# A change to a kernel

A Trainium2 kernel in Tile. Each change is traced through the code before it is run; then its result is given, and at the end why.

## The inputs

From the reference program:

~~~python
D_MODEL = 1024
BATCH = 1
SEQ = 2048
DEPTH = 1
N_Q_HEADS = 16
N_KV_HEADS = 2
HEAD_DIM = 64
Q_GROUP = N_Q_HEADS // N_KV_HEADS
ATTN_WIDTH = N_Q_HEADS * HEAD_DIM
KV_WIDTH = N_KV_HEADS * HEAD_DIM
WINDOW = 128
BLOCK = 128
NEG_INF = -1e30
NUM_BUCKETS = 32
MAX_DISTANCE = 128
POOL_WINDOWS = (2, 4, 8, 16)
N_POOL_GROUPS = 4
POOL_WIDTH = D_MODEL
POOL_GROUP_WIDTH = POOL_WIDTH // N_POOL_GROUPS
DEEPNORM_ALPHA = (2 * DEPTH) ** 0.25
DEEPNORM_BETA = (8 * DEPTH) ** -0.25
LN_EPS = 1e-5
SPLITS = (ATTN_WIDTH, KV_WIDTH, KV_WIDTH, ATTN_WIDTH, POOL_WIDTH, POOL_WIDTH, D_MODEL, D_MODEL)
IN_WIDTH = sum(SPLITS)
kernel_name = "hybrid_swa_sink_pool_deepnorm_adaln"
_drawn_inputs = setup_inputs
def setup_inputs(seed: int = 0) -> dict:
    key = jax.random.key(seed)
    ks = jax.random.split(key, 16)
    f32 = jnp.float32
    n = lambda k, shape: jax.random.normal(k, shape, f32)
    return {
        "x": n(ks[0], (BATCH, SEQ, D_MODEL)),
        "c": n(ks[1], (BATCH, D_MODEL)),
        "rel_bias": 0.5 * n(ks[2], (NUM_BUCKETS, N_Q_HEADS)),
        "w_ada": 0.1 * D_MODEL ** -0.5 * n(ks[3], (DEPTH, D_MODEL, 3 * D_MODEL)),
        "b_ada": 0.01 * n(ks[4], (DEPTH, 3 * D_MODEL)),
        "w_in": D_MODEL ** -0.5 * n(ks[5], (DEPTH, D_MODEL, IN_WIDTH)),
        "sinks": n(ks[6], (DEPTH, N_Q_HEADS)),
        "w_pool_mix": POOL_GROUP_WIDTH ** -0.5 * n(ks[7], (DEPTH, N_POOL_GROUPS, POOL_GROUP_WIDTH, POOL_GROUP_WIDTH)),
        "pool_scale": 1.0 + 0.1 * n(ks[8], (DEPTH, POOL_WIDTH)),
        "w_attn_proj": DEEPNORM_BETA * ATTN_WIDTH ** -0.5 * n(ks[9], (DEPTH, ATTN_WIDTH, D_MODEL)),
        "w_pool_proj": DEEPNORM_BETA * POOL_WIDTH ** -0.5 * n(ks[10], (DEPTH, POOL_WIDTH, D_MODEL)),
        "w_out": DEEPNORM_BETA * D_MODEL ** -0.5 * n(ks[11], (DEPTH, D_MODEL, D_MODEL)),
        "ln_gain": 1.0 + 0.02 * n(ks[12], (DEPTH, D_MODEL)),
        "ln_bias": 0.02 * n(ks[13], (DEPTH, D_MODEL)),
    }
def setup_inputs(seed=0):
    import zlib
    import numpy as np
    out = dict(_drawn_inputs(seed))
    spreads = {}
    factors = {'c': 4.439,
     'rel_bias': 8.0,
     'w_ada': 4.447,
     'b_ada': 8.0,
     'sinks': 8.0,
     'pool_scale': 7.063,
     'w_attn_proj': 3.191,
     'ln_gain': 2.89,
     'ln_bias': 2.747}
    for name, (base, spread) in spreads.items():
        noise = np.random.default_rng([zlib.crc32(name.encode()), seed]).standard_normal(out[name].shape)
        drawn = base * np.exp(spread * noise) if base else spread * noise
        out[name] = __import__('jax').numpy.asarray(drawn.astype(out[name].dtype))
    for name, factor in factors.items():
        out[name] = (out[name] * factor).astype(out[name].dtype)
    return out
~~~

## The kernel

This version passes the check below. Parts that the changes do not touch are left out, as marked.

~~~python
import math
from contextlib import ExitStack
from itertools import cycle
import numpy as np
import concourse.bass as bass
import concourse.tile as tile
from concourse import mybir
from concourse.masks import make_identity
from concourse._compat import with_exitstack
F32 = mybir.dt.float32
F32R = mybir.dt.float32r
AF = mybir.ActivationFunctionType
ALU = mybir.AluOpType
PSUM = bass.MemoryType.PSUM
DRAM = bass.MemoryType.DRAM
P = 128
D = 1024
S = 2048
KT = D // P
CH = 512
NCH = S // CH
NB = CH // P
HEADS = 16
HD = 64
# ... lines 25 to 30 left out
POOL_W = (2, 4, 8, 16)
# ... lines 32 to 70 left out
):
    nc = tc.nc
    pe, act, dve, pool, sp = (Ordered(tc, e) for e in (nc.tensor, nc.scalar, nc.vector, nc.gpsimd, nc.sync))
    dp = ctx.enter_context(tc.tile_pool(name="dp", bufs=1, space=DRAM))
    cp = ctx.enter_context(tc.tile_pool(name="cp", bufs=1))
    ps = ctx.enter_context(tc.tile_pool(name="ps", bufs=1, space=PSUM))
    wp = ctx.enter_context(tc.tile_pool(name="wp", bufs=1))
# ... lines 78 to 80 left out
    sets = {n: set_tile(n) for n in ("B11", "T1", "B21")}
    ident = cp.tile([P, P], F32, name="ident")
    mod = cp.tile([P, 24], F32, name="mod")
# ... lines 84 to 86 left out
    fix = cp.tile([P, 4, 16], F32, name="fix")
    mhalf = cp.tile([P, 1], F32, name="mhalf")
    warm = cp.tile([P, 1], F32, name="warm")
    wmix_d = dp.tile([KT, P, KT, P], F32, name="wmix_d")
    e_d = dp.tile([HEADS, ET], F32, name="e_d")
    e_rep = dp.tile([P, HEADS, ET], F32, name="e_rep")
    gate_d = dp.tile([KT, P], F32, name="gate_d")
    def set_store(name):
        return {n: dp.tile([2, P, 2, CH], F32, name=f"{name}_{n}") for n in set_names}
    u1_d = set_store("u1")
    wo_d = set_store("wo")
    ain_d = [set_store(f"ain{s}") for s in range(2)]
    pin_d = [set_store(f"pin{s}") for s in range(2)]
    gates_d = {n: dp.tile([2, KT, 2, P, CH], F32, name=f"{n}_d") for n in ("ag", "pg", "ma", "mp")}
    q_d = dp.tile([2, KT, 2, 2, P, CH], F32, name="q_d")
# ... lines 102 to 107 stand in the diff
    def cols2(t, n):
        return t[:, n * D : (n + 1) * D]
    def as32(ap):
        return ap.bitcast(F32)
    def low(engine, dst, src, hi):
        engine.tensor_tensor(dst, src, as32(hi), ALU.subtract)
    def mm(*args, **kw):
        pe.matmul(*args, **kw)
    def mm3(acc, whi, wlo, uhi, ulo, start, stop, **kw):
        mm(acc, whi, uhi, start=start, stop=False, **kw)
# ... lines 118 to 124 stand in the diff
    class Pools:
        def __init__(self, name, **bufs):
            self.name, self.bufs, self.turns = name, bufs, {}
            self.n = 0
# ... lines 129 to 134 stand in the diff
        def weights(self):
            return wp.tile([P, 4, CH], F32, tag="W", bufs=2, name="W")
        def last(self, own):
            return (self.t if own else wp).tile([P, CH], F32, tag="A22", bufs=2, name="A22")
        def split(self):
            return wp.tile([P, D], F32R, tag="wset", bufs=4, name="w_set")
        def turn_of(self, ring):
            return next(self.turns[ring]) if ring in self.turns else None
        def spare(self, dt=F32):
            room = self.turn_of("spare")
            if room is not None:
                return room
            return self.t.tile([P, D], dt, tag="spare", bufs=self.bufs["spare"], name="spare")
        def own(self, name="x", dt=F32, tag="x"):
# ... lines 149 to 157 stand in the diff
        a, d = eng
        t = sets[name]
        a.copy(t[:, i, 0, :], src)
        low(d, t[:, i, 1, :], src, t[:, i, 0, :])
    def put(store, name, i, src):
        sp.dma_start(store[name][i // 2, :, i % 2, :], src)
    def sums_to(ph, store, i, load, work):
# ... lines 165 to 167 left out
        def fetch():
            b.extend((ph.spare(), ph.spare()))
            b.reverse()
            for r in (1, 0):
                load(b[r], r)
        def sub(out, a, c):
            return lambda: pool.tensor_tensor(x(*out), x(*a), x(*c), ALU.subtract)
        todo = [(0, fetch), (2, lambda: work(b[0], 0)), (2.5, lambda: work(b[1], 1))]
# ... lines 176 to 181 left out
        for at, name, z in (
            (3.2, "B11", (0, 0)), (3.4, "B21", (1, 0)), (3.5, "B22", (1, 1)),
            (6.5, "T1", (0, 1)), (7.5, "T2", (1, 1)), (8.5, "T4", (1, 0)), (9, "T3", (0, 0)),
        ):
            todo.append((at, lambda name=name, z=z: put(store, name, i, x(*z))))
        return sorted(todo, key=lambda t: t[0])
    class Quad:
        def __init__(self, srcs, consume):
            self.srcs, self.consume = srcs, consume
        def load_w(self, ph, q=nc.sync, a12=True):
# ... lines 192 to 197 left out
        def load_last(self, ph, own, q=nc.sync):
            self.a22 = ph.last(own)
            q.dma_start(self.a22, self.srcs[1][:, CH:])
        def load(self, ph, own, q=nc.sync, a12=True):
# ... lines 202 to 215 left out
        def late(self, e=nc.gpsimd):
            x = self.w
            e.tensor_tensor(x[:, 3, :], x[:, 3, :], x[:, 1, :], ALU.subtract)
        def first(self):
            return self.w[:, 0:2]
        def second(self):
            return self.w[:, 1::2]
        def third(self):
            return self.w[:, 2:4]
    def halves(hi, lo):
        return [(hi[:, x * CH : (x + 1) * CH], lo[:, x * CH : (x + 1) * CH]) for x in range(2)]
    def by_two(t):
        return t.rearrange("p (a c) -> p a c", a=2)
    def pair_split(ph, raw, a=nc.scalar, d=nc.vector):
        hi, lo = ph.split(), ph.split()
        a.copy(by_two(hi), raw)
        low(d, by_two(lo), raw, by_two(hi))
        return halves(hi, lo)
    def half_split(ph, raw, a=nc.scalar, d=nc.vector):
        s = ph.split()
        hi, lo = s[:, 0:CH], s[:, CH:]
# ... lines 237 to 243 stand in the diff
            cols = slice(i * P, (i + 1) * P)
            mm3(
                acc,
                hi[:, cols],
                lo[:, cols],
                t[:, i, 0, :],
                t[:, i, 1, :],
                first and i == 0,
# ... lines 252 to 264 stand in the diff
        st = []
# ... lines 266 to 272 stand in the diff
                q.late()
                product(c, w[1], "T2")
            else:
                nc.vector.tensor_tensor(c, c, copy[0], ALU.add)
                nc.scalar.copy(p5, b)
            tick()
            nc.vector.tensor_tensor(b, c, p5, ALU.add)
            if not copy:
                product(a, w[0], "B21")
            tick()
            q.consume(ph, 0, 0, a)
            st.append((q, b, c, p5))
# ... lines 285 to 312 left out
    now, due = [0], []
    def defer(ticks, f):
        due.append((now[0] + ticks, len(due), f))
    def run_due(every=False):
        while due and (every or any(d[0] <= now[0] for d in due)):
            d = min(due, key=lambda d: d[:2])
            due.remove(d)
            d[2]()
    def ring(ph, groups, opened, hooks, nxt, after):
        pos = [0, 0]
        def tick():
            for f in hooks.get((pos[0], pos[1]), ()):
                f()
            for f in hooks.get((pos[0] - len(groups), pos[1]), ()):
                f()
            pos[1] += 1
            now[0] += 1
            run_due()
        for gi, grp in enumerate(groups):
            pos[:] = [gi, 0]
            own = gi % 2 == 0 and gi + 1 < len(groups)
            back(ph, grp, opened, (groups + [nxt])[gi + 1], own, tick)
            if gi + 1 < len(groups):
                opened = [front(ph, q, tick) for q in groups[gi + 1]]
# ... lines 337 to 363 stand in the diff
            hi, lo = ph.split(), ph.split()
# ... lines 365 to 378 stand in the diff
                z = seq[i + 2]
                defer(1, lambda z=z: z.load_w(ph, sp))
                defer(2, lambda z=z: z.load_last(ph, False, sp))
                defer(5, lambda z=z: z.sum1(pool))
            tick()
            more = i + 1 < len(quads)
# ... lines 385 to 401 stand in the diff
            gi, at = 0, int(start + offset)
            while gi + 1 < len(sizes) and at >= sizes[gi]:
                at -= sizes[gi]
                gi += 1
            assert at < sizes[gi]
            hooks.setdefault((gi, at), []).append(f)
    TURNS = (
        ("B11", 0, 3), ("T1", 1, 5), ("T2", 3, 7), ("B21", 4, 9), ("T3", 7, 11), ("B22", 8, 13), ("T4", 10, 16),
    )
    def turn_sets(store):
        todo = []
        def raw(name, half):
# ... lines 414 to 418 left out
        for name, at, then in TURNS:
# ... lines 420 to 427 left out
    def kv_quad(s):
        def keep_k(ph, t, src):
            hi, lo = ph.c("k_hi", F32R), ph.c("k_lo", F32R)
            nc.scalar.copy(hi, src)
            low(nc.vector, lo, src, hi)
            defer(2, lambda: [sp.dma_start(cols(k_d[s, :, n, :], t), as32(x)) for n, x in enumerate((hi, lo))])
        def turn_v(ph, t, vt):
            vtp = bank(("pt", "pv")[t]).rearrange("p (b a d) -> p b a d", b=NB, a=2)
            for b in range(NB):
                pe.transpose(vtp[:, b].rearrange("p a d -> p (a d)"), vt[:, b * P : (b + 1) * P], ident)
            hi, lo = (ph.c(n, F32R).rearrange("p (b a d) -> p b a d", b=NB, a=2) for n in ("v_hi", "v_lo"))
            nc.scalar.copy(hi, vtp)
            low(nc.vector, lo, vtp, hi)
            to = v_d[s, :, NB * t : NB * (t + 1)]
            defer(2, lambda: [sp.dma_start(to[:, :, :, n * HD : (n + 1) * HD], as32(x)) for n, x in enumerate((hi, lo))])
        def consume(ph, mi, t, src):
            if mi == 0:
                keep_k(ph, t, src)
# ... lines 446 to 452 stand in the diff
            hi, lo = ph.c("q_hi", F32R), ph.c("q_lo", F32R)
            on["act"].activation(hi, src, AF.Copy, scale=-0.125)
            on["dve"].scalar_tensor_tensor(lo, src, -0.125, as32(hi), ALU.mult, ALU.subtract)
            defer(2, lambda: [sp.dma_start(q_d[s, m + mi, t, n], as32(x)) for n, x in enumerate((hi, lo))])
        return Quad((win[TQ + m], win[TQ + m + 1]), consume)
    def gate_quad(s, name, base, m, full):
        def consume(ph, mi, t, src):
            g = ph.c("sig")
            on["act"].activation(g, src, AF.Tanh, scale=0.5)
            if full:
                on["dve"].scalar_tensor_tensor(g, g, 1.0, src, ALU.add, ALU.mult)
            defer(2, lambda: sp.dma_start(gates_d[name][s, m + mi, t], g))
# ... lines 465 to 472 left out
        return ph.t.tile([P, D], F32, tag=f"wide{i}", bufs=1, name=f"wide{i}")
# ... lines 474 to 517 left out
        for at, f in ((1, sums), (2, squares), (3, power), (4, scale), (6, store)):
# ... lines 519 to 521 left out
    def last_norm(row, z):
        st, mv, rs = (carry[:, row - 13, a:b] for a, b in ((0, 12), (12, 14), (14, 15)))
# ... lines 524 to 546 left out
    def bias_rows():
# ... lines 548 to 552 left out
        for b in range(BUCKETS):
# ... lines 554 to 556 left out
            lo_t, hi_t = 255 - int(ds[-1]), 255 - int(ds[0])
            n = hi_t - lo_t + 1
            assert n == len(ds)
            pool.tensor_scalar(
                et[:, lo_t : hi_t + 1], rel[:, b : b + 1].to_broadcast([HEADS, n]), -1.0, None, ALU.mult
            )
# ... lines 563 to 569 stand in the diff
        kvt, qts, bts = {}, {}, {}
        Es, Ls, pts, xs, pvs, outs, ags, kept = {}, {}, {}, {}, {}, {}, {}, {}
        def load_k(kv):
            k = kvt["k"] = tp.tile([P, 2, P + D], F32R, tag="kk", bufs=1, name="kk")
            mine = slice(kv * HD, (kv + 1) * HD)
            for half in range(2):
                at = slice(half * HD, (half + 1) * HD)
                if s:
                    sp.dma_start(as32(k[at, :, 0:P]), k_d[0, mine, :, D - P :])
                sp.dma_start(as32(k[at, :, P:]), k_d[s, mine])
        def load_v(kv):
            v = kvt["v"] = tp.tile([P, 2 * NB + 1, P], F32R, tag="vv", bufs=1, name="vv")
            if s:
                sp.dma_start(as32(v[:, 0]), v_d[0, :, 2 * NB - 1, kv])
            sp.dma_start(as32(v[:, 1:]), v_d[s, :, :, kv])
        def load_q(h):
# ... lines 586 to 599 stand in the diff
            if n < N:
                j = n // U
                Ls[n] = tp.tile([P, 2, 257], F32, tag="L", bufs=3, name="L")
                pool.tensor_copy(Ls[n][:, :, 256], nsink[:, 2 * j : 2 * j + 2])
        def k0_of(n):
            return P if s == 0 and n % U == 0 else 0
        def values(n):
            k0 = k0_of(n)
            pv = pvs[n] = bank("pv")[:, 0 : 2 * P].rearrange("p (h q) -> p h q", h=2)
            pair = xs.pop(n)
            todo = [(hf, x) for hf in range(k0 // P, 2) for x in pair]
            for i, (hf, x) in enumerate(todo):
                mm(pv, kvt["v"][:, n % U + hf, :], x[:, hf], start=i == 0, stop=i == len(todo) - 1)
        def scores(n):
            k0, b, q = k0_of(n), n % U, qts[n // 2]
            lg = bank("lg").rearrange("p (h k) -> p h k", h=2)
            at = n % 2 * P
            for h in range(2):
                for hl in range(2):
                    mm(
                        lg[:, h, k0:],
                        q[:, h, at : at + P],
                        kvt["k"][:, hl, b * P + k0 : (b + 2) * P],
                        start=h == 0 and hl == 0,
                        stop=hl == 1,
                        skip_group_check=True,
                    )
            return lg
        def transposes(n):
            L = Ls.pop(n)
            pt = ps.tile([P, 2, 2, P], F32, tag="pt", bufs=1, name="pt")
            for hf in range(k0_of(n) // P, 2):
                for h in range(2):
                    pe.transpose(pt[:, hf, h, :], L[:, h, hf * P : (hf + 1) * P], ident)
            return pt
        def finish(j, t):
            x, gate = outs[j, t], ags.pop((j, t))
            i, half = j // 2, j % 2
            pool.tensor_tensor(x, x, gate, ALU.mult)
            if (half, t) == (0, 1):
                b11 = outs[j, 0]
                pool.tensor_tensor(x, x, b11, ALU.subtract)
            if (half, t) != (1, 1):
                name = {(0, 0): "B11", (0, 1): "T1", (1, 0): "B21"}[half, t]
                defer(1, lambda: put(ain_d[s], name, i, x))
                return
            b11, t1, b21 = (outs.pop(z) for z in ((j - 1, 0), (j - 1, 1), (j, 0)))
            outs.pop((j, 1))
            pool.tensor_tensor(t1, x, t1, ALU.subtract)
            pool.tensor_tensor(b11, t1, b11, ALU.subtract)
            pool.tensor_tensor(b21, b21, t1, ALU.subtract)
# ... lines 651 to 675 stand in the diff
                nm = tp.tile([P, 2], F32, tag="nm", bufs=3, name="nm")
                sm = tp.tile([P, 2], F32, tag="sm", bufs=3, name="sm")
                for h in range(2):
                    dve.tensor_tensor_reduce(
                        L[:, h, e0:256],
                        lg[:, h, e0:],
                        bts[j][:, h, e0:],
                        1.0,
                        nsink[:, 2 * j + h : 2 * j + h + 1],
                        ALU.add,
# ... lines 686 to 688 left out
                    act.activation(
                        L[:, h, e0:257],
                        L[:, h, e0:257],
                        AF.Exp,
                        bias=nm[:, h : h + 1],
                        scale=-1.0,
# ... lines 695 to 700 stand in the diff
                if bb == 0:
                    outs[jj, tt] = tp.tile([P, CH], F32, tag="st", bufs=5, name="st")
                if bb == 1:
                    ags[jj, tt] = tp.tile([P, CH], F32, tag="ag", bufs=1, name="ag")
                    sp.dma_start(ags[jj, tt], gates_d["ag"][s, jj, tt])
                for h in range(2):
                    dve.tensor_tensor(
# ... lines 708 to 794 stand in the diff
        nc.vector.memset(fix[:, g, :], 1.0)
        for i in range(w - 1):
            nc.vector.memset(fix[:, g, i : i + 1], w / (i + 1.0))
    nc.scalar.activation(warm, mhalf, AF.Exp)
    rooms = {}
    def fold_parts(ph, g):
        m, r, w = [], [], []
        def fetch():
            for half in range(2):
                r.append(ph.spare())
                sp.dma_start(r[-1], wpt[g, half])
        def fetch_mix():
            sp.dma_start(rooms["w"][:, 2 * D :], mix[g])
        def split(half):
            if half == 0:
                m.extend(ph.own(n, F32R) for n in ("mhi", "mlo"))
                raw = rooms["w"][:, 2 * D :]
                act.copy(m[0], raw)
                low(dve, m[1], raw, m[0])
            w[:] = (cols2(rooms["k"], n) for n in range(2))
            act.copy(w[0], r[half])
            low(dve, w[1], r[half], w[0])
        accs = []
        def fold(half):
            mhi, mlo = m
            hi, lo = w
            for i in range(0, 4, 2):
                acc = bank("pt" if i else "pv").rearrange("p (e c) -> p e c", e=2)
                accs.append((4 * half + i, acc))
                for e in range(2):
                    for ct in range(2):
                        a0 = ct * CH + (i + e) * P
                        cols = slice(ct * 256, (ct + 1) * 256)
                        mm3(acc[:, e], hi[:, a0 : a0 + P], lo[:, a0 : a0 + P], mhi[:, cols], mlo[:, cols], ct == 0, ct == 1)
        def keep():
            for k, acc in accs:
                st = ph.c("st").rearrange("p (m e d) -> p m e d", m=2, e=2)
                act.copy(st.rearrange("p m e d -> p e m d"), acc.rearrange("p e (m d) -> p e m d", m=2))
                dst = wmix_d[2 * g : 2 * g + 2, :, k : k + 2, :].rearrange("m p k d -> p m k d")
                pool.dma_start(dst, st)
            accs.clear()
        return (
            (0, fetch),
            (2, fetch_mix),
            (4, lambda: split(0)),
            (5, lambda: fold(0)),
            (6, lambda: (keep(), split(1))),
            (7, lambda: fold(1)),
# ... lines 843 to 849 stand in the diff
            wa.append(ph.turn_of("extra"))
            sp.dma_start(wa[0], wada[m])
        def work():
            dve.tensor_tensor_reduce(
                wa[0], wa[0], cb, 1.0, mod[:, m : m + 1], ALU.mult, ALU.add, mod[:, m : m + 1]
            )
        return (0, fetch), (3, work)
    def chunk_quads(s):
        def gates(name, base, full):
            return {m: gate_quad(s, name, base, m, full) for m in range(0, KT, 2)}
        q = {m: q_quad(s, m) for m in range(0, KT, 2)}
# ... lines 861 to 869 stand in the diff
        sg = ph.t.tile([P, KT], F32, tag="sg", bufs=1, name="sg")
        cb = ph.t.tile([P, D], F32, tag="cb", bufs=1, name="cb")
        big = ph.t.tile([P, 2 * D], F32, tag="big", bufs=1, name="head_big")
        more_big = ph.t.tile([P, 2 * D + CH], F32, tag="big2", bufs=1, name="head_big2")
        small = ph.t.tile([P, 2 * D], F32, tag="small", bufs=1, name="head_small")
        early = [cp.tile([P, 4 * D], F32, tag=f"set_{n}", name=f"head_{n}") for n in ("T4", "T3", "B22")]
        places = [cols2(t, i) for t in early for i in range(4)] + [cols2(t, i) for t in (big, more_big) for i in range(2)]
        ws = [places[2 * k : 2 * k + 2] for k in range(KT)]
        late = [small[:, i * D : (i + 1) * D] for i in range(2)]
        sp.dma_start(ct, ccol)
        sp.dma_start(cb, c.partition_broadcast(P))
        act.dma_start(mod, bada)
# ... lines 882 to 884 left out
        sets["T2"] = set_tile("T2")
        act.activation(sg, ct, AF.Tanh, scale=0.5)
        dve.tensor_scalar(sg, sg, 0.5, 0.5, ALU.mult, ALU.add)
        dve.tensor_tensor(ct, ct, sg, ALU.mult)
        act.activation(late[0], cb, AF.Tanh, scale=0.5)
# ... lines 890 to 893 left out
        xs, ts, sums, starts = {}, {}, {}, []
# ... lines 895 to 937 left out
        def closing(k):
# ... lines 939 to 941 left out
            hi, lo = sets["T1"][:, k, 0, :], sets["T1"][:, k, 1, :]
            scale = mod[:, KT + k : KT + k + 1]
# ... lines 944 to 948 left out
        opened = [[bank(), bank(), None, None] for q in grp]
# ... lines 950 to 959 left out
        def first_pair(x):
            grp[x].sum1(dve)
            starts.append(pair_split(ph, grp[x].first(), act, dve))
            grp[x].mid(dve)
# ... lines 964 to 967 left out
        opening(1)
        difference(1)
        middle(0)
        modulate_x(1)
# ... lines 972 to 978 stand in the diff
            if name == "T2":
                product(c, w[1], name, True, i0, i1)
            else:
                product(a, w[0], name, False, i0, i1)
        for k in range(2, KT):
# ... lines 984 to 988 left out
            if k == 7:
                more(0, "T2", 0, 1)
# ... lines 991 to 1012 left out
        sets["T3"] = set_tile("T3")
# ... lines 1014 to 1018 left out
            sets["T4"] = set_tile("T4")
        def late_parts(name, c):
            return lambda: [parts(name, i, xs[4 + i][c]) for i in range(4)]
        sets["B22"] = set_tile("B22")
# ... lines 1023 to 1025 left out
    def planner(groups):
        hooks = {}
        def at(group, pos, f):
            hooks.setdefault((group, pos), []).append(f)
        return hooks, at
    def after_start(nxt):
        return nxt[0:2]
    turns = {}
    def first_chunk_start(ph, groups, nxt):
        opened, cb, rest = head(ph, groups[0])
# ... lines 1036 to 1038 left out
        ph.turns["spare"] = cycle([None, None] + [cols2(rooms["w"], n) for n in range(2)])
        ph.turns["extra"] = cycle([cols2(rooms["v"], n) for n in range(2)])
        hooks, at = planner(groups)
        for n, f in rest:
            at(0, n, f)
# ... lines 1044 to 1050 stand in the diff
    def second_chunk_start(ph, opened, groups, nxt):
        hooks, at = planner(groups)
        planned(hooks, turns["now"], False)
        cb = ph.t.tile([P, D], F32, tag="cb", bufs=1, name="cb")
        def gate_rows():
            dve.tensor_scalar(mod[:, 16:24], mod[:, 16:24], 0.5, None, ALU.mult)
            act.dma_start(gate_d.rearrange("k p -> p k"), mod[:, 16:24], allow_slow_non_contiguous=True)
            act.dma_start(cb, gate_d.rearrange("k p -> (k p)").partition_broadcast(P))
        at(0, 0, gate_rows)
        def load_wo(x, k):
            for n in range(2):
                sp.dma_start(cols(x, n), wout[k, n])
        for i in range(4):
            ks = (i, 4 + i)
            todo = sums_to(
# ... lines 1066 to 1069 left out
                lambda x, r: dve.tensor_tensor(x, x, cb, ALU.mult),
            )
            steps(hooks, groups, 2 + 4 * i, todo)
        ring(ph, groups, opened, hooks, nxt, False)
    def chunk_end(ph, s, opened, groups, nxt, store):
# ... lines 1075 to 1081 stand in the diff
                todo = sums_to(
                    ph,
                    u1_d,
                    i,
# ... lines 1086 to 1092 stand in the diff
    def pairs(make):
        return [[make(m), make(m + 2)] for m in (0, 4)]
    chunks = [chunk_quads(s) for s in range(2)]
    attn0 = pairs(lambda m: attn_quad(0, m))
    opened = None
# ... lines 1098 to 1118 stand in the diff
            phases.append((pairs(lambda m, s=s: pool_quad(s, m)), pin_d[s]))
        outs = [out_quad(k) for k in range(0, S // P, 2)]
        phases.append(([outs[i : i + 2] for i in range(0, 8, 2)], wo_d))
        for i, (groups, store) in enumerate(phases):
            hooks = {}
            planned(hooks, turns["now"], False)
            nxt = []
            if i + 1 < len(phases):
                turns["now"] = turn_sets(phases[i + 1][1])
                planned(hooks, turns["now"], True)
                nxt = phases[i + 1][0][0]
# ... lines 1130 to 1141 left out
            opened = ring(ph, groups, opened, hooks, nxt, bool(nxt))
        run_due(True)
_INS = ['xt', 'xr', 'c', 'ccol', 'relT', 'wadat', 'wada', 'bada', 'win', 'wpt', 'sinks', 'mix', 'pscale', 'wap', 'wpp', 'wout', 'gain', 'lnb']
_OUT = (S, D)
def kernel(**inputs):
# ... lines 1147 to 1178 left out
    for name in _INS:
        v = np.ascontiguousarray(laid[name])
        arrays[f"in_{name}_dram"] = v
        args.append(nc.dram_tensor(f"in_{name}_dram", v.shape, mybir.dt.from_np(v.dtype), kind="ExternalInput").ap())
    args.append(nc.dram_tensor("out_0_dram", _OUT, F32, kind="ExternalOutput").ap())
# ... lines 1184 to 1187 left out
~~~

## The check

Each version is built for the chip and then run in the instruction-level simulator with its race detector on. The run must end, and the outputs must be finite and agree with the reference within bounds. A version can fail by a data race, a semaphore race, a deadlock, NaN or inf, wrong values, a read of memory that it has not written, or a refusal by the build. The simulator fills memory that was never written with NaN and refuses most reads of bytes that still belong to an earlier tile. Tile gives a tile its slot at its first write; tiles of one tag take their slots in the order in which the code first writes them, while other ready work may be reordered; a deadlock over slots is found when the kernel is built.

## Change 1, to the kernel above

~~~diff
--- before.py
+++ after.py
@@ -102,6 +102,7 @@
     k_d = dp.tile([2, P, 2, D], F32, name="k_d")
     v_d = dp.tile([2, P, 2 * NB, 2, P], F32, name="v_d")
     px_d = dp.tile([KT, P, S], F32, name="px_d")
+    pw_d = dp.tile([KT, P, S], F32, name="pw_d")
     y_d = dp.tile([S // P, P, KT, P], F32, name="y_d")
     def cols(t, n):
         return t[:, n * CH : (n + 1) * CH]
@@ -118,7 +119,10 @@
         mm(acc, whi, ulo, start=False, stop=False, **kw)
         mm(acc, wlo, uhi, start=False, stop=stop, **kw)
     def bank(tag="mm"):
-        return ps.tile([P, CH], F32, tag=tag, bufs=5 if tag == "mm" else 1, name=tag)
+        if tag in ("c1", "pv"):
+            return phase_ps["now"].tile([P, CH], F32, tag=tag, bufs=phase_ps["pv"] if tag == "pv" else 1, name=tag)
+        return ps.tile([P, CH], F32, tag=tag, bufs=4 if tag == "mm" else 1, name=tag)
+    phase_ps = {}
     on = {"act": nc.scalar, "dve": nc.vector}
     def pin(flag):
         on.update({"act": act, "dve": dve} if flag else {"act": nc.scalar, "dve": nc.vector})
@@ -129,6 +133,10 @@
         def __enter__(self):
             self.stack = ExitStack()
             self.t = self.stack.enter_context(tc.tile_pool(name=self.name, bufs=1, reuse_waits="tile"))
+            phase_ps["now"] = self.stack.enter_context(
+                tc.tile_pool(name=self.name + "_ps", bufs=1, space=PSUM, reuse_waits="tile")
+            )
+            phase_ps["pv"] = self.bufs.get("pv", 1)
             return self
         def __exit__(self, *e):
             self.stack.close()
@@ -149,9 +157,9 @@
             return self.t.tile([P, CH], dt, tag=tag, bufs=self.bufs[tag], name=name)
         def c(self, name="c", dt=F32):
             self.n += 1
-            if "more" in self.bufs and self.n % (3 + self.bufs["more"]) >= 3:
+            if "more" in self.bufs and self.n % (4 + self.bufs["more"]) >= 4:
                 return self.own(name, dt, "more")
-            return wp.tile([P, CH], dt, tag="c", bufs=3, name=name)
+            return wp.tile([P, CH], dt, tag="c", bufs=4, name=name)
         def p(self, name):
             return wp.tile([P, CH], F32, tag="p", bufs=2, name=name)
     def split_set(name, i, src, eng):
@@ -237,7 +245,7 @@
         a.copy(hi, raw)
         low(d, lo, raw, hi)
         return hi, lo
-    def product(acc, w, name, first=False, i0=0, i1=4):
+    def product(acc, w, name, first=False, i0=0, i1=4, beat=None):
         t = sets[name]
         hi, lo = w
         for i in range(i0, i1):
@@ -252,13 +260,15 @@
                 i == 3,
                 skip_group_check=True,
             )
-    def front(ph, q, tick):
+            if beat:
+                beat()
+    def front(ph, q, tick, beat=None):
         w = pair_split(ph, q.first())
         q.mid()
         a, b = bank(), bank()
-        product(a, w[0], "B11", True)
+        product(a, w[0], "B11", True, beat=beat)
         tick()
-        product(b, w[1], "T1", True)
+        product(b, w[1], "T1", True, beat=beat)
         tick()
         return a, b, None, None
     def back(ph, grp, opened, nxt, own, tick):
@@ -266,7 +276,7 @@
         for x, (q, (a, b, c, w, *copy)) in enumerate(zip(grp, opened)):
             p5 = ph.p("p5")
             if w is None:
-                c = bank("mm" if x else "lg")
+                c = bank("c1" if x else "lg")
                 nc.scalar.copy(c, a)
                 nc.scalar.copy(p5, b)
                 w = pair_split(ph, q.second())[::-1]
@@ -337,27 +347,29 @@
         if after:
             return [front(ph, q, tick) for q in nxt]
         return None
-    def solos(ph, quads, nxt, beat):
+    def solos(ph, quads, nxt, beat, hooks):
         seq = quads + nxt
+        at = [0]
         def tick():
+            for f in hooks.get(at[0], ()):
+                f()
+            at[0] += 1
             now[0] += 1
             run_due()
-            beat()
         w = pair_split(ph, seq[0].first())
         seq[0].mid()
         for i, q in enumerate(quads):
             hi, lo = ph.split(), ph.split()
             act.copy(by_two(hi), q.second())
             low(dve, by_two(lo), q.second(), by_two(hi))
-            pool_late = q.late
-            pool_late(pool)
+            q.late(pool)
             ws = halves(hi, lo)[::-1]
             a, b = bank(), bank()
-            product(a, w[0], "B11", True)
+            product(a, w[0], "B11", True, beat=beat)
             c = bank()
             act.copy(c, a)
             tick()
-            product(b, w[1], "T1", True)
+            product(b, w[1], "T1", True, beat=beat)
             p5 = ph.p("p5")
             act.copy(p5, b)
             tick()
@@ -365,14 +377,14 @@
             act.copy(by_two(hi), q.third())
             low(pool, by_two(lo), q.third(), by_two(hi))
             wt = halves(hi, lo)[::-1]
-            product(c, ws[1], "T2")
+            product(c, ws[1], "T2", beat=beat)
             dve.tensor_tensor(b, c, p5, ALU.add)
             tick()
-            product(a, ws[0], "B21")
+            product(a, ws[0], "B21", beat=beat)
             q.consume(ph, 0, 0, a)
             tick()
             wl = half_split(ph, q.a22, act, dve)
-            product(c, wt[1], "T3")
+            product(c, wt[1], "T3", beat=beat)
             dve.tensor_tensor(p5, c, p5, ALU.add)
             q.consume(ph, 1, 1, p5)
             if i + 2 < len(seq):
@@ -385,17 +397,17 @@
             if more:
                 hi, lo = ph.split(), ph.split()
                 act.copy(by_two(hi), seq[i + 1].first())
-            product(b, wt[0], "B22")
+            product(b, wt[0], "B22", beat=beat)
             if more:
                 low(dve, by_two(lo), seq[i + 1].first(), by_two(hi))
                 seq[i + 1].mid(pool)
                 w = halves(hi, lo)
             q.consume(ph, 0, 1, b)
             tick()
-            product(c, wl, "T4")
+            product(c, wl, "T4", beat=beat)
             q.consume(ph, 1, 0, c)
             tick()
-        return [front(ph, q, tick) for q in nxt]
+        return [front(ph, q, tick, beat) for q in nxt]
     def steps(hooks, groups, start, todo, tail=()):
         sizes = [5 * len(g) + 2 * len(n) for g, n in zip(groups, groups[1:] + [tail])]
         for offset, f in todo:
@@ -446,7 +458,7 @@
             else:
                 vt = ph.c("vt")
                 nc.scalar.activation(vt, src, AF.Copy, scale=0.5)
-                defer(1, lambda: turn_v(ph, t, vt))
+                defer(2, lambda: turn_v(ph, t, vt))
         return Quad((win[TK], win[TV]), consume)
     def q_quad(s, m):
         def consume(ph, mi, t, src):
@@ -563,7 +575,7 @@
         pool.dma_start(e_d, et)
     def spread_bias(j):
         act.dma_start(e_rep[:, 2 * j : 2 * j + 2, :], e_d[2 * j : 2 * j + 2, :].partition_broadcast(P))
-    def overlay(ph, s, n_ticks):
+    def overlay(ph, s, n_slots):
         tp = ph.t
         U = 2 * NB
         N = KT * U
@@ -586,14 +598,14 @@
             if h >= N // 2:
                 return
             j, t, c = h // NB, h // 2 % 2, h % 2
-            q = qts[h] = tp.tile([P, 2, 2 * P], F32R, tag="qs", bufs=3, name="qs")
+            q = qts[h] = tp.tile([P, 2, 2 * P], F32R, tag="qs", bufs=2, name="qs")
             for n in range(2):
                 src = q_d[s, j, t, n][:, c * 2 * P : (c + 1) * 2 * P].rearrange("(h d) c -> d h c", h=2)
                 sp.dma_start(as32(q[n * HD : (n + 1) * HD]), src)
         def load_bias(j):
             if j >= KT:
                 return
-            bt = bts[j] = tp.tile([P, 2, 2 * P], F32, tag="bt", bufs=2, name="bt")
+            bt = bts[j] = tp.tile([P, 2, 2 * P], F32, tag="bt", bufs=1, name="bt")
             e_src = e_rep[:, 2 * j : 2 * j + 2, :]
             sp.dma_start(bt, bass.AP(e_src.tensor, e_src.offset + P - 1, [[HEADS * ET - 1, P], [ET, 2], [1, 2 * P]]))
         def new_l(n):
@@ -651,25 +663,25 @@
             for name, z in (("B22", x), ("T2", t1), ("T3", b11), ("T4", b21)):
                 defer(1, lambda name=name, z=z: put(ain_d[s], name, i, z))
         def step(n):
+            lg = scores(n) if n < N else None
+            pt = transposes(n - 2) if 0 <= n - 2 < N else None
             if n - 3 in xs:
                 values(n - 3)
-            lg = scores(n) if n < N else None
-            pt = transposes(n - 2) if 0 <= n - 2 < N else None
             if n - 1 in Es:
                 E, e0, sm = Es.pop(n - 1)
                 dve.reciprocal(sm, sm)
                 act.activation(E[:, 0, e0:256], E[:, 0, e0:256], AF.Copy, scale=sm[:, 0:1])
                 dve.tensor_scalar(E[:, 1, e0:256], E[:, 1, e0:256], sm[:, 1:2], None, ALU.mult)
-            o2 = None
-            if n - 3 in pvs:
-                o2 = tp.tile([HD, 2, P], F32, tag="o2", bufs=1, name="o2")
-                act.copy(o2, pvs[n - 3][HD:])
             if pt is not None:
                 h0 = k0_of(n - 2) // P
                 hi = tp.tile([P, 2, 2, P], F32R, tag="pth", bufs=1, name="pth")
                 lo = tp.tile([P, 2, 2, P], F32R, tag="ptl", bufs=1, name="ptl")
                 xs[n - 2] = hi, lo
                 act.copy(hi[:, h0:], pt[:, h0:])
+            o2 = None
+            if n - 3 in pvs:
+                o2 = tp.tile([HD, 2, P], F32, tag="o2", bufs=1, name="o2")
+                act.copy(o2, pvs[n - 3][HD:])
             if lg is not None:
                 j, e0 = n // U, k0_of(n)
                 L = Ls[n]
@@ -695,6 +707,8 @@
                         accum_out=sm[:, h : h + 1],
                     )
                 Es[n] = L, e0, sm
+            if pt is not None:
+                low(dve, lo[:, h0:], pt[:, h0:], hi[:, h0:])
             if o2 is not None:
                 pv = pvs.pop(n - 3)
                 jj, tt, bb = (n - 3) // U, (n - 3) // NB % 2, (n - 3) % NB
@@ -708,87 +722,97 @@
                         outs[jj, tt][h * HD : (h + 1) * HD, bb * P : (bb + 1) * P], pv[0:HD, h, :], o2[:, h, :], ALU.add
                     )
                 if bb == NB - 1:
-                    finish(jj, tt)
-            if pt is not None:
-                low(dve, lo[:, h0:], pt[:, h0:], hi[:, h0:])
+                    defer(1, lambda: finish(jj, tt))
+            if n < N and n % 2 == 0:
+                load_q(n // 2 + 1)
+            if n < N and n % U == U - 1:
+                load_bias(n // U + 1)
             new_l(n + 1)
-            if n < N and n % 2 == 0:
-                load_q(n // 2 + 2)
-            if n < N and n % U == 2:
-                load_bias(n // U + 1)
-        at = [0, 0.0, 2]
+        at = [0, 0.0, 10]
+        rate = (N + 3) / (n_slots - 32.0)
         def beat():
             n, credit, rest = at
-            at[1] += N / (n_ticks - 10.0)
             if rest:
                 at[2] -= 1
-            elif at[1] >= 1 and n < N + 3:
+                return
+            at[1] += rate
+            if at[1] >= 1 and n < N + 3:
                 step(n)
                 at[0] += 1
                 at[1] -= 1
                 if n == N // 2 - 1:
                     load_k(1)
-                    at[2] = 2
+                    at[2] = 8
                 if n == N // 2 + 2:
                     load_v(1)
-                    at[2] = 1
+                    at[2] = 5
         def finish_up():
             while at[0] < N + 3:
                 step(at[0])
                 at[0] += 1
+            run_due(True)
         load_k(0)
+        load_q(0)
+        load_bias(0)
         load_v(0)
-        for h in range(2):
-            load_q(h)
-        load_bias(0)
         new_l(0)
         return beat, finish_up
+    def window_jobs(ph, s, m):
+        g, w, C2 = m // 2, POOL_W[m // 2], CH // 2
+        def part(c):
+            c0 = (4 * s + c) * C2
+            job = {}
+            def fetch():
+                vb = job["v"] = ph.t.tile([P, 16 + C2], F32, tag="vb", bufs=1, name="vb")
+                if c0:
+                    sp.dma_start(vb, px_d[m, :, c0 - 16 : c0 + C2])
+                else:
+                    pool.memset(vb[:, 0:16], 0.0)
+                    sp.dma_start(vb[:, 16:], px_d[m, :, 0:C2])
+            def window():
+                cur, k = job["v"], 1
+                while k < w:
+                    nx = ph.t.tile([P, 16 + C2], F32, tag="nxt", bufs=2, name="nxt")
+                    lo_t = 16 - (w - 2 * k)
+                    pool.tensor_tensor(nx[:, lo_t:], cur[:, lo_t:], cur[:, lo_t - k : 16 + C2 - k], ALU.add)
+                    cur, k = nx, 2 * k
+                if not c0:
+                    pool.tensor_tensor(cur[:, 16:32], cur[:, 16:32], fix[:, g, :], ALU.mult)
+                job["s"] = cur[:, 16:]
+            def less():
+                pl = job["s"]
+                dve.scalar_tensor_tensor(pl, pl, 1.0 / w, job["v"][:, 16:], ALU.mult, ALU.subtract)
+            def keep():
+                sp.dma_start(pw_d[m, :, c0 : c0 + C2], job["s"])
+            return (0, fetch), (2, window), (3, less), (4, keep)
+        return [part(c) for c in range(4)]
     def pool_job(ph, s, m, t, kept):
-        g, w, job = m // 2, POOL_W[m // 2], {}
-        i, half = m // 2, m % 2
+        i, half, job = m // 2, m % 2, {}
         def fetch():
-            vb = job["v"] = ph.t.tile([P, 16 + CH], F32, tag="vb", bufs=2, name="vb")
-            c0 = (2 * s + t) * CH
-            if c0:
-                sp.dma_start(vb, px_d[m, :, c0 - 16 : c0 + CH])
-            else:
-                pool.memset(vb[:, 0:16], 0.0)
-                sp.dma_start(vb[:, 16:], px_d[m, :, 0:CH])
+            x = kept[m, t] = ph.own("st", tag="st")
+            sp.dma_start(x, cols(pw_d[m], 2 * s + t))
             job["g"] = ph.own("pg", tag="pg")
             sp.dma_start(job["g"], gates_d["pg"][s, m, t])
-        def window():
-            cur, k = job["v"], 1
-            while k < w:
-                nx = ph.t.tile([P, 16 + CH], F32, tag="nxt", bufs=3, name="nxt")
-                lo_t = 16 - (w - 2 * k)
-                pool.tensor_tensor(nx[:, lo_t:], cur[:, lo_t:], cur[:, lo_t - k : 16 + CH - k], ALU.add)
-                cur, k = nx, 2 * k
-            if s == 0 and t == 0:
-                pool.tensor_tensor(cur[:, 16:32], cur[:, 16:32], fix[:, g, :], ALU.mult)
-            job["s"] = cur
         def gated():
-            pl, x = job["s"][:, 16:], ph.own("st", tag="st")
-            dve.scalar_tensor_tensor(pl, pl, 1.0 / w, job["v"][:, 16:], ALU.mult, ALU.subtract)
-            dve.tensor_tensor(x, pl, job["g"], ALU.mult)
-            kept[half, t] = x
+            x = kept[m, t]
+            dve.tensor_tensor(x, x, job["g"], ALU.mult)
             if (half, t) == (0, 1):
-                dve.tensor_tensor(x, x, kept[0, 0], ALU.subtract)
+                dve.tensor_tensor(x, x, kept[m, 0], ALU.subtract)
         def sums():
-            x = kept[half, t]
+            x = kept[m, t]
             if (half, t) != (1, 1):
                 put(pin_d[s], {(0, 0): "B11", (0, 1): "T1", (1, 0): "B21"}[half, t], i, x)
                 return
-            b11, t1, b21 = kept[0, 0], kept[0, 1], kept[1, 0]
+            b11, t1, b21 = kept[m - 1, 0], kept[m - 1, 1], kept[m, 0]
             dve.tensor_tensor(t1, x, t1, ALU.subtract)
             dve.tensor_tensor(b11, t1, b11, ALU.subtract)
             dve.tensor_tensor(b21, b21, t1, ALU.subtract)
             put(pin_d[s], "B22", i, x)
         def stores():
             if (half, t) == (1, 1):
-                for name, z in (("T2", kept[0, 1]), ("T3", kept[0, 0]), ("T4", kept[1, 0])):
+                for name, z in (("T2", kept[m - 1, 1]), ("T3", kept[m - 1, 0]), ("T4", kept[m, 0])):
                     put(pin_d[s], name, i, z)
-                kept.clear()
-        return (0, fetch), (3, window), (5, gated), (6, sums), (7, stores)
+        return (0, fetch), (2, gated), (3, sums), (4, stores)
     make_identity(nc, ident)
     nc.vector.memset(mhalf, -0.5)
     for g, w in enumerate(POOL_W):
@@ -843,7 +867,7 @@
             (8, keep),
         )
     def modulate(u, k):
-        dve.tensor_scalar(u, u, mod[:, 8 + k : 9 + k], mod[:, k : k + 1], ALU.mult, ALU.add)
+        act.activation(u, u, AF.Identity, bias=mod[:, k : k + 1], scale=mod[:, KT + k : KT + k + 1])
     def gate_modulation(ph, m, cb):
         wa = []
         def fetch():
@@ -861,9 +885,9 @@
         x = {m: mix_quad(s, m) for m in range(0, KT, 2)}
         ag, pg = gates("ag", TAG, True), gates("pg", TPG, True)
         ma, mp = gates("ma", TMA, False), gates("mp", TMP, False)
-        start = [[kv_quad(s), q[0]], [ag[0], pg[0]]]
-        alone = [q[2], ag[2], q[4], ag[4], q[6], ag[6], pg[2], x[0], x[2], x[4], x[6], pg[4], pg[6]]
-        end = [[ma[0], ma[2]], [ma[4], ma[6]], [mp[0], mp[2]], [mp[4], mp[6]]]
+        start = [[kv_quad(s), ag[0]], [q[0], mp[0]]]
+        alone = [q[2], ag[2], x[0], x[2], q[4], ag[4], x[4], q[6], ag[6], x[6], ma[0], ma[2], ma[4]]
+        end = [[pg[0], pg[2]], [pg[4], pg[6]], [ma[6], mp[2]], [mp[4], mp[6]]]
         return start, alone, end
     def head(ph, grp):
         ct = ph.t.tile([P, KT], F32, tag="ct", bufs=1, name="ct")
@@ -972,7 +996,7 @@
         first_pair(1)
         def second_pair(x):
             o, u2 = opened[x], ph.p("u2")
-            o[2:] = bank("mm" if x else "lg"), pair_split(ph, grp[x].second(), act, dve)[::-1], u2
+            o[2:] = bank("c1" if x else "lg"), pair_split(ph, grp[x].second(), act, dve)[::-1], u2
             act.copy(u2, o[0])
         def more(x, name, i0, i1):
             a, b, c, w, _ = opened[x]
@@ -1044,7 +1068,7 @@
         for j in range(KT):
             at(0, 7 + j // 4, lambda j=j: spread_bias(j))
         for g in range(4):
-            steps(hooks, groups, (3, 7, 11, 15)[g], fold_parts(ph, g))
+            steps(hooks, groups, (6, 9, 12, 15)[g], fold_parts(ph, g))
         for i in range(8):
             steps(hooks, groups, 6 + 2 * i, gate_modulation(ph, 2 * KT + i, cb))
         ring(ph, groups, opened, hooks, nxt, False)
@@ -1075,7 +1099,7 @@
         hooks, at = planner(groups)
         kept = {}
         for n in range(2 * KT):
-            steps(hooks, groups, 3 * n, pool_job(ph, s, n // 2, n % 2, kept), nxt)
+            steps(hooks, groups, (17 + 3 * n // 2) if n < 8 else (32 + 9 * (n - 8) // 4), pool_job(ph, s, n // 2, n % 2, kept), nxt)
         if s == 0:
             for i in range(4):
                 ks = (i, 4 + i)
@@ -1086,7 +1110,7 @@
                     lambda x, r, ks=ks: sp.dma_start(x, xt[1, ks[r]]),
                     lambda x, r, ks=ks: modulate(x, ks[r]),
                 )
-                steps(hooks, groups, (0, 9, 18, 27)[i], todo)
+                steps(hooks, groups, (0, 5, 15, 25)[i], todo)
         turns["now"] = turn_sets(store)
         planned(hooks, turns["now"], True)
         return ring(ph, groups, opened, hooks, nxt, True)
@@ -1098,21 +1122,26 @@
     for s in range(2):
         start, alone, end = chunks[s]
         if s == 0:
-            with Pools("g0", spare=2, x=3) as ph:
+            with Pools("g0", spare=2, x=2) as ph:
                 first_chunk_start(ph, start, alone)
         else:
             with Pools("g1", spare=9) as ph:
                 second_chunk_start(ph, opened, start, alone)
-        with Pools(f"o{s}") as ph:
+        with Pools(f"o{s}", pv=2) as ph:
             pin(True)
-            beat, finish_up = overlay(ph, s, 7 * len(alone) + 4)
-            opened = solos(ph, alone, end[0], beat)
+            beat, finish_up = overlay(ph, s, 4 * (7 * len(alone) + 4))
+            hooks = {}
+            for m in range(KT):
+                for c, part in enumerate(window_jobs(ph, s, m)):
+                    for at, f in part:
+                        hooks.setdefault(25 + 8 * m + 2 * c + at, []).append(f)
+            opened = solos(ph, alone, end[0], beat, hooks)
             finish_up()
             pin(False)
-        with Pools(f"e{s}", spare=4, pg=2, st=5) as ph:
+        with Pools(f"e{s}", spare=4, pg=2, st=8, more=1) as ph:
             nxt, store = (attn0[0], ain_d[0]) if s else (chunks[1][0][0], u1_d)
             opened = chunk_end(ph, s, opened, end, nxt, store)
-    with Pools("mix", spare=1, more=2) as ph:
+    with Pools("mix", spare=1, more=1) as ph:
         phases = []
         for s in range(2):
             phases.append((pairs(lambda m, s=s: attn_quad(s, m)) if s else attn0, ain_d[s]))
~~~

### Trace

1. The hunks in order.
- `pw_d` is a new DRAM tile.
- `bank`: `mm` goes from 5 to 4; `pv` moves to a PSUM pool per phase (2 in `o`, else 1), and so does `c` from `mm`, under the new tag `c1`.
- `c` goes from 3 to 4 buffers, with the modulus in `Pools.c` changed to match.
- `product` and `front` take `beat`; `back` and `head` use `c1` for `c`; `solos` takes per-tick `hooks`.
- `turn_v` is deferred by 2 ticks.
- `overlay`: `qs` 3 to 2, `bt` 2 to 1, the step reordered, `finish` deferred, rests and rate in beats.
- `window_jobs` is new: tags `vb` (1) and `nxt` (2). `pool_job` reads `pw_d`.
- `modulate` goes to ScalarE; quads are reordered; fold, pool and sum start ticks move; phase buffer counts change.

2. PSUM. `ps` holds 4 `mm`, 1 `lg` and 1 `pt`, which is 6 banks. A `g` phase adds `c1` and one `pv`, giving 8. An `o` phase adds two `pv`, giving 8; `solos` never asks for `c1`. Fronts that cross phases hold only `mm` tiles (`a, b = bank(), bank()`). Two quads in `back` need four `mm` plus `lg` and `c1`, which fits.

3. `mm` in `solos`. First writes go a, c, b. The next quad's a takes the fourth bank, its c takes the old a (consumed after B21), and its b takes the old b (consumed after B22). Each release stands earlier in the code. This closes.

4. Fold parts at starts 6, 9, 12, 15. The last offset is 15+8=23. Group sizes are 14 and 10, so position 9 of group 1 exists. Part g's `fold(1)` (+7) and part g+1's `split(0)` share a tick, and part g's hook was appended first. The same holds for `keep` (+8) against the next `fold(0)`. The two `x` buffers are enough for `mhi`, `mlo`.

5. Beats. A quad has 7 products of 4 beats, so 13×28=364, plus 16 in the fronts: 380 = `n_slots`. The rate is 67/348, about 5.19 beats a step. Rests take 23, leaving 357 against the 348 needed. All steps run inside `solos`.

6. Loads against stores. `load_q(8)` comes at step 14, near beat 88; q[2] is stored by about beat 36. `load_q(16)` comes near beat 171, with q[4] in beats 112 to 140. `load_q(24)` comes near beat 267, with q[6] in 196 to 224. Gates for jj=6 load near beat 298, with ag[6] stored by about 260. `q[0]` stands first in its start group, so its deferred stores but the last precede the end of `ring`; the last comes on the first tick of `solos`, ahead of `load_q(4)`. No read runs ahead of its writer in the printed lines. The writer of `px_d` is left out.

7. Overlay slots. `qs` with 2: load h+1 is issued at step 2h, after `scores(2h-1)`, the last read of h-1. `bt` with 1: reloaded after the step with n%8=7. `load_v(1)` follows step 34, where `values(31)` ran. `finish` runs at the next tick, before the `ag` load two steps later. These close.

8. `modulate` as `activation(..., AF.Identity, bias, scale)` has per-partition scalars in SBUF. It computes scale·u+bias, as before; the Trainium skill's ScalarE page gives `func(scale * in + bias)`. Legal.

9. Hook order in `window_jobs`. Hooks stand at `25 + 8 * m + 2 * c + at`, with fetch 0, window 2, less 3, keep 4. A fetch therefore falls on every odd tick from 25 to 87. On odd tick t, `window` of part k-1 runs, then `fetch` of part k. `less` of part k-1 follows on tick t+1, and it reads `job["v"][:, 16:]`.
`nxt`: `keep` of part k at +4 precedes `window` of part k+1 on that same tick, so two buffers suffice.
`vb` is different. It has `bufs=1`, so the fetch of part k on tick t needs a slot that is freed only by `less` of part k-1, later in the code. Can that forward release form a cycle?

10. The fetch is `sp.dma_start(vb, ...)`; `sp` is an `Ordered` queue, as are `act`, `dve` and `pool`. The body of `Ordered` is left out; its name and its use for pinned streams say that each engine keeps code order. While the fetch waits for the slot, later `sp` stores wait behind it. The question is whether a VectorE instruction before `less` needs one of those stores.

11. Stores free the `c` tiles. In `solos` a quad has 7 ticks, with consumes before local ticks 3, 4, 5 and 6. `defer(2, ...)` makes a consume before tick 3 store in tick 4's `run_due`, one before tick 4 store in tick 5's, and so on, each after that tick's hooks.

12. q[4] is `alone[4]`, so its local ticks 0 to 6 are ticks 28 to 34. Each consume takes two `c` tiles, `q_hi` and `q_lo`. Pair 2 is made before tick 32 and stored in tick 33. Pair 3 is made before tick 33 and stored in tick 34. Pair 4 is made before tick 34. When pair 4 is first written, the four `c` slots hold pairs 2 and 3, since the `o` phase has no `more`. Pair 4 needs the tick-33 store of pair 2.

13. Tick 33 = 25+8·1+0: `window` of part (0,3), then `fetch` of part (1,0), then the pair 2 store. In chunk 0 that fetch begins with `pool.memset(vb[:, 0:16], 0.0)`, and its DMA into the same tile follows, so the slot wait holds it equally. `less` of part (0,3) is a hook of tick 34, after pair 4's `on["dve"].scalar_tensor_tensor(lo, ...)`, and `pin(True)` makes that the ordered `dve`.

14. The cycle: pair 4's `lo` needs `hi` and a free `c` slot; the slot needs the pair 2 store; that store is behind the (1,0) fetch on `sp`; the fetch needs `vb` freed by `less` (0,3); `less` is behind pair 4's `lo` on `dve`. Nothing printed breaks it.

15. Could parity rescue it? q[6] is `alone[7]`, ticks 49 to 55. Pair 3, before tick 54, needs pair 1's store in tick 53, which is behind the fetch on tick 53; that fetch waits for `less` on tick 54. The same cycle closes one pair earlier. A one-tile gate quad has four consumes for four slots and does not meet it this way.

16. Remaining places. `pool_job` keys `kept` by `m`, and `pw_d` is written throughout the `o` phase before the `e` phase reads it. The last window hook is 25+56+6+4=91, below the 95 ticks. SBUF growth in the `o` phase is near 1.2 KiB (c +2, qs and bt -4, windows about +3.2); the total cannot be formed.

17. Weighing. Values, first reads and banks close. The slot cycle of step 14 is met whenever `sp` and `dve` keep code order, and slots are settled while the kernel is built. The remaining doubt is the unseen body of `Ordered`. The forecast is a deadlock over the single `vb` slot, found at the build.

Verdict before the run: it deadlocks (chance of passing: 14 in 100).

### Result

The version deadlocked.

~~~text
DeadlockException: Deadlock detected!
Tile vb_2877 (needed by I-2878, InstMemset from kernel.py::47) is waiting for a slot of tag 'vb' (without tag= or offset=, a tile's tag is its name) of pool 'o0' (bufs=1); all of that tag's slots are held by vb_2749.
Tile q_hi_2936 (needed by I-2938, InstActivation from kernel.py::47) is waiting for a slot of tag 'c' of pool 'wp' (bufs=4); all of that tag's slots are held by q_hi_2804, q_hi_2870, q_lo_2805, q_lo_2871.
If the tiles on a line above must be live at the same time, raise bufs= for their tag or give some of them another tag.
  line 1213, in kernel: with _tile.TileContext(nc) as tc:
~~~

## Trying a fix

Step 14 found it: vb_2877, written first by the memset, waits for vb_2749, the only `vb` buffer, while q_hi_2936 waits for the four `c` slots of pairs 2804/2805 and 2870/2871. The repair must place each `fetch` behind the previous part's `less`, without more SBUF.

~~~diff
--- before.py
+++ after.py
@@ -785,5 +785,5 @@
             def keep():
                 sp.dma_start(pw_d[m, :, c0 : c0 + C2], job["s"])
-            return (0, fetch), (2, window), (3, less), (4, keep)
+            return (1, fetch), (2, window), (3, less), (4, keep)
         return [part(c) for c in range(4)]
     def pool_job(ph, s, m, t, kept):
~~~

Parts are two ticks apart, so a fetch at offset 1 shares its tick with the previous part's `less` at offset 3, whose hook was appended first. The `vb` release then stands earlier in code, as do the `nxt` releases and the `c` stores. Nothing grows, and the last hook stays at tick 91. Doubt remains about SBUF totals and about the `e`, `g1` and `mix` phases, which this deadlock may have hidden. Chance of passing: 77 in 100.

The patched version gave wrong values.

~~~text
output 0 (1, 2048, 1024): relative error 1.922e-01 (under 2e-2 is asked for); farthest at (0, 2023, 218): -1.5723152160644531 for -12.409212112426758
~~~

### A second try, on top of the first

The slot deadlock is gone; a fault that it hid now shows: 1.922e-01, farthest at row 2023. In `back`, `nc.scalar.copy(c, a)` seeds `c`, and `product(c, w[1], "T2")` adds without `start`. The Trainium skill's PSUM page says that such an add needs set written-bits, which engine writes never set. The change moved `c1` into the phase pools, whose banks likely take over those of the previous phase's `pv`. `values` starts a group there over columns 0 to 255 only, clearing the whole bank's bits and leaving columns 256 to 511 clear. There the T2 product replaces the seed. A repair must set all 512 bits before the seed. A `c1` kept in `ps` would need nine banks in an `o` phase, so `bank` does it, for `back` and `head` alike; `mm` and `lg` end fully written.

~~~diff
--- before.py
+++ after.py
@@ -121,5 +121,9 @@
     def bank(tag="mm"):
         if tag in ("c1", "pv"):
-            return phase_ps["now"].tile([P, CH], F32, tag=tag, bufs=phase_ps["pv"] if tag == "pv" else 1, name=tag)
+            acc = phase_ps["now"].tile([P, CH], F32, tag=tag, bufs=phase_ps["pv"] if tag == "pv" else 1, name=tag)
+            if tag == "c1":
+                for i in range(4):
+                    mm(acc[:, i * P : (i + 1) * P], ident, ident, start=i == 0, stop=i == 3, skip_group_check=True)
+            return acc
         return ps.tile([P, CH], F32, tag=tag, bufs=4 if tag == "mm" else 1, name=tag)
     phase_ps = {}
~~~

Four matmuls of 128 columns, only the first with `start`, leave all 512 written-bits set, and the copy then replaces their data. `ident` is written before any phase, and the previous `c1` is consumed earlier in the code, so no forward wait arises. No bank or SBUF byte is added. The doubts are the unseen bank placement, the left-out seeding lines of `head`, and a second value fault behind the same message. Chance of passing: 80 in 100.

The patched version passed the check.

The pass confirms both patches together: no slot deadlock, and values within bounds. It does not show which request for `c1` met clear bits, and the patched version was not run on a chip. Both cure their faults. "The repair must place each `fetch` behind" and "A repair must set all 512 bits" say too much: a second `vb` buffer, if SBUF has room for it, and an add outside PSUM are other routes. The fetch gives up one tick of lead over `window`. Four matmuls run at every `c1` request, though bits set once last through the phase. The bank placement was inferred. The second try says that the change moved `c1`; the tag is new, and it is `c` that moved there from `mm`. The printed call in `head`, `product(c, w[1], name, True, i0, i1)`, starts its T2 group over all 512 columns, so the priming there is not what that product needs; it was not tested alone.

## Why change 1 failed

Two rules decide the case. The first comes from the check's statement: first writes of a tag follow code order and wait for a release. A release that stands later in code is safe only if no queue held up by the wait leads back to it. Before the change, `vb` had two buffers and nothing of the window work ran in `solos`.

The second comes from the Trainium skill's PSUM page: a matmul with `start` clears the written-bits of the whole bank in the quadrants that it writes, and sets them only on its own columns. A later matmul without `start` adds where the bit is set and overwrites where it is clear, whatever ScalarE has copied there. Before the change, `c` came from `mm` or `lg`, apart from the bank of `pv`. The second run bears this out: setting the bits of `c1` was its only change, and the values came right.

On a chip. The build stops while the instructions are being ordered, so no program exists and nothing reaches a chip.

The trace in hindsight. The forecast of a deadlock was right. Steps 9 to 14 decided it: the forward release of the one `vb` slot, then the four `c` slots holding pairs 2 and 3.

Recounts agree: fetches on odd ticks 25 to 87, 380 beats, 95 ticks, `less` of (0,3) on tick 34.

Step 17's "Values, first reads and banks close" claims too much. Step 2 counted the banks, but no step asked whether the written-bits of a `c1` bank are set before `product(c, w[1], "T2")` adds onto the ScalarE copy. With only the fetch moved, the version built and gave wrong values; the patched version, which also sets those bits, passed. The second cycle of step 15 was not run on its own, since the build stopped first.

Steps 10 and 14 rested on the left-out body of `Ordered`; the result bears out that reading.

To carry over. When staged hooks fetch into a single-slot tag, check that the last reader of part k stands in code before the fetch of part k+1. If it stands a tick later, follow what the stalled DMA queue holds back, here the stores that free the `c` tiles. When a PSUM tile moves to another pool, also check which written-bits its bank may inherit before a matmul adds onto a copied seed.
